# A change to a kernel

A Trainium2 kernel in Tile. Each change is traced through the code before it is run; then its result is given, and at the end why.

## The inputs

From the reference program:

~~~python
D_MODEL = 1024
BATCH = 1
SEQ = 256
DEPTH = 2
PLE_DIM = 256
D_FF = 2816
D_RNN = D_MODEL
RNN_BLOCKS = 16
RNN_BW = D_RNN // RNN_BLOCKS
CONV_W = 4
RG_C = 8.0
N_HEADS = 8
HEAD_DIM = 128
D_ATTN = N_HEADS * HEAD_DIM
Q_BLOCK = 128
N_IN = 2 * D_RNN + 3 * D_ATTN + N_HEADS + 2 * D_MODEL
EPS = 1e-6
GRID_W = 64
CTX_LEN = 256
CONV_WIDTH = 31
CONV_PAD = (CONV_WIDTH - 1) // 2
N_Q_HEADS = 16
N_KV_HEADS = 4
HEAD_DIM_2 = 64
WINDOW = 128
BLOCK = 128
ROPE_BASE = 10000.0
NORM_EPS = 1e-6
N_MOD = 9
N_CONV_LAYERS = (DEPTH + 1) // 2
N_ATTN_LAYERS = DEPTH // 2
Q_DIM = N_Q_HEADS * HEAD_DIM_2
KV_DIM = N_KV_HEADS * HEAD_DIM_2
_drawn_inputs = setup_inputs
def setup_inputs(seed=0):
    out = dict(first_inputs(seed))
    for name, value in second_inputs(seed + 1).items():
        if name != "x":
            out[name + "_2"] = value
    return out
def setup_inputs(seed=0):
    import zlib
    import numpy as np
    out = dict(_drawn_inputs(seed))
    spreads = {}
    factors = {'merge_b': 8.0,
     'rg_ba': 24.613,
     'rg_bx': 8.0,
     'q_norm': 5.802,
     'k_norm': 6.455,
     'ple_norm': 4.62,
     'ple_b_gate': 8.0,
     'conv_pw1_b_2': 8.0,
     'conv_dw_b_2': 5.441,
     'conv_ln_g_2': 2.688,
     'conv_ln_b_2': 7.131,
     'conv_pw2_b_2': 4.57,
     'attn_sink_2': 8.0}
    for name, (base, spread) in spreads.items():
        noise = np.random.default_rng([zlib.crc32(name.encode()), seed]).standard_normal(out[name].shape)
        drawn = base * np.exp(spread * noise) if base else spread * noise
        out[name] = __import__('jax').numpy.asarray(drawn.astype(out[name].dtype))
    for name, factor in factors.items():
        out[name] = (out[name] * factor).astype(out[name].dtype)
    return out
~~~

## The kernel

This version passes the check below. Parts that the changes do not touch are left out, as marked.

~~~python
import math
from contextlib import ExitStack, nullcontext
import numpy as np
import concourse.bass as bass
from concourse import mybir
from concourse._compat import with_exitstack
F32 = mybir.dt.float32
F32R = mybir.dt.float32r
BF16 = mybir.dt.bfloat16
AF = mybir.ActivationFunctionType
ALU = mybir.AluOpType
AX = mybir.AxisListType
PSUM = bass.MemoryType.PSUM
P = 128
D = 1024
KT = 8
S = 256
FF = 2816
FT = 22
EPS = 1e-6
NEG = -1.0e30
RG_C = 8.0
CONVW = 31
CPAD = 15
NPE = 12
BG_IN = 2.2
BG_OUT = 2.6
BG_PLE = 3.0
BG_X = 18.0
ADA_X = 0
ADA_J = 4
WARM = 14
BG_0 = 8.0
RPS = 2
ADA_F = 3
AHEAD = 8
LATE = (7, 8)
NT256 = 6
NT512 = 4
WB = 5
NBIG = 13
ULEN = S + 2 * CPAD
_VSPEC = []
for _l in range(2):
    _VSPEC += [
        (f"ffn1_norm{_l}", 8), (f"mix_norm{_l}", 8), (f"merge_b{_l}", 16), (f"conv_w{_l}", 32),
        (f"conv_b{_l}", 8), (f"rg_ba{_l}", 8), (f"rg_bx{_l}", 8), (f"q_norm{_l}", 1),
        (f"k_norm{_l}", 1), (f"f_b{_l}", 1), (f"ffn2_norm{_l}", 8), (f"ple_norm{_l}", 8),
        (f"ple_b{_l}", 8),
    ]
_VSPEC += [("lam", 16), ("final_norm", 8), ("final_g", 8), ("c", 8), ("c_ctx", 8)]
_VSPEC += [(f"norm_g{_l}", 24) for _l in range(2)]
_VSPEC += [("pw1_b", 16), ("dw_w", 248), ("dw_b", 8), ("ln_g", 8), ("ln_b", 8), ("pw2_b", 8), ("sink", 16)]
_VSPEC += [(f"ada_b{_l}", 72) for _l in range(2)]
VOFF = {}
NV = 0
for _n, _w in _VSPEC:
    VOFF[_n] = (NV, _w)
    NV += _w
NVS = VOFF["ada_b0"][0]
_CSPEC = [("ident", 128), ("tri", 128), ("triT", 128), ("sel", 32), ("oneh", 8), ("rot", 128), ("cos", 256), ("sin", 256)]
COFF = {}
NC_ = 0
for _n, _w in _CSPEC:
    COFF[_n] = (NC_, _w)
    NC_ += _w
def _constants():
    c = np.zeros((P, NC_), np.float32)
    def put(n, a):
        o, w = COFF[n]
        c[: a.shape[0], o : o + w] = a
    i = np.arange(P)
    put("ident", np.eye(P, dtype=np.float32))
    put("tri", np.where(i[None, :] <= i[:, None], 0.0, NEG).astype(np.float32))
    put("triT", np.where(i[:, None] <= i[None, :], 0.0, NEG).astype(np.float32))
    d = i % 64
    half = (d // 16) % 2
    partner = np.where(half == 0, i + 16, i - 16)
    rot = np.zeros((P, P), np.float32)
    rot[partner, i] = 1.0
# ... lines 81 to 86 left out
    put("cos", np.cos(ang).astype(np.float32))
    put("sin", (np.sin(ang) * np.where(half == 0, -1.0, 1.0)[:, None]).astype(np.float32))
    put("sel", np.tile(np.eye(32, dtype=np.float32), (4, 1)))
    oh = np.zeros((40, 8), np.float32)
# ... lines 91 to 94 left out
def _lay_ffin(w):
    return w.reshape(KT, P, 2, FT, P).transpose(3, 1, 2, 0, 4).reshape(FT, P, 2 * KT * P)
def _lay_ffout(w):
    return w.reshape(FT, P, KT, P).transpose(2, 1, 0, 3).reshape(KT, P, FT * P)
def _lay_cols(w, width):
    n = w.shape[1] // width
    return w.reshape(KT, P, n, width).transpose(2, 1, 0, 3).reshape(n, P, KT * width)
def _lay_ws(w):
    n = w.shape[1] // (2 * P)
    return w.reshape(KT, P, n, 2, P).transpose(2, 1, 3, 0, 4).reshape(n, P, 2 * KT * P)
def _col(v):
    return v.reshape(-1, P).T
def layout(inputs):
# ... lines 108 to 113 left out
    def put(n, x):
        o, w = VOFF[n]
        vec[: x.shape[0], o : o + w] = x
# ... lines 117 to 172 left out
    wq = w[:, :1024].reshape(1024, 16, 64)[:, heads].reshape(1024, 1024)
    out["aq"] = _lay_ws(wq)
    out["ak"] = _lay_ws(w[:, 1024:1280])
    out["av"] = _lay_cols(w[:, 1280:1536], 256)
    wo = a["attn_w_o_2"][0].reshape(16, 64, 1024)[heads].reshape(1024, 1024)
    out["ao"] = _lay_ws(wo)
    return {k: np.ascontiguousarray(v) for k, v in out.items()}
@with_exitstack
def tile_body(ctx, tc, I, out, stop=None, dbg=None):
    nc = tc.nc
    V, A, G, T = nc.vector, nc.scalar, nc.gpsimd, nc.tensor
    cp = ctx.enter_context(tc.tile_pool(name="cp", bufs=1))
    wp = ctx.enter_context(tc.tile_pool(name="wp", bufs=WB))
    big = ctx.enter_context(tc.tile_pool(name="big", bufs=NBIG))
    tp = ctx.enter_context(tc.tile_pool(name="tp", bufs=2))
    sp = ctx.enter_context(tc.tile_pool(name="sp", bufs=8))
    pm = ctx.enter_context(tc.tile_pool(name="pm", bufs=4, space=PSUM))
    pst = ctx.enter_context(tc.tile_pool(name="pst", bufs=3, space=PSUM))
    pad = ctx.enter_context(tc.tile_pool(name="pad", bufs=1, space=PSUM))
    uid = [0]
    def nm(s):
        uid[0] += 1
        return f"{s}_{uid[0]}"
    X = cp.tile([P, KT, 2 * S], F32, tag="X", name="X")
    vec = cp.tile([P, NVS], F32, tag="vec", name="vec")
    ones = cp.tile([P, P], F32, tag="ones", name="ones")
    V.memset(ones, 1.0)
    nc.sync.dma_start(vec[:, 0:8], I["vec"][:, 0:8])
    raw0 = wp.tile([P, 2048], F32, tag="wraw", name="wraw0", bufs=2)
    for h in range(2):
        for k in range(4 * h, 4 * h + 4, 2):
            nc.sync.dma_start(X[:, k : k + 2, 0:S], I["x0"][:, k : k + 2, :])
        nc.sync.dma_start(raw0[:, h * 1024 : (h + 1) * 1024], I["fi_a0"][0, :, h * 1024 : (h + 1) * 1024])
    def vc(n, j=0, w=1):
        return vec[:, VOFF[n][0] + j : VOFF[n][0] + j + w]
    mhalf = cp.tile([P, 8], F32, tag="mhalf", name="mhalf")
    V.memset(mhalf, -0.5)
    ident = cp.tile([P, P], F32, tag="ident", name="ident")
    sel = cp.tile([P, 32], F32, tag="sel", name="sel")
    identb = cp.tile([P, P], BF16, tag="identb", name="identb")
    tri = cp.tile([P, P], BF16, tag="trib", name="trib")
    triT = cp.tile([P, P], BF16, tag="triTb", name="triTb")
    oneh = cp.tile([40, 8], F32R, tag="onehr", name="onehr")
    def constants():
        nc.sync.dma_start(vec[:, 8:], I["vec"][:, 8:NVS])
        t = bigt([P, NC_])
        nc.sync.dma_start(t, I["cst"])
        c = lambda n: t[:, COFF[n][0] : COFF[n][0] + COFF[n][1]]
        V.tensor_copy(ident, c("ident"))
        V.tensor_copy(sel, c("sel"))
        V.tensor_copy(identb, c("ident"))
        V.tensor_copy(tri, c("tri"))
        V.tensor_copy(triT, c("triT"))
        V.tensor_copy(oneh, c("oneh")[:40])
    newest = [None, None]
    class Chunk:
        def __init__(self, src, E=2048, raw=None):
            if raw is None:
                raw = wp.tile([P, 2048], F32, tag="wraw", name=nm("wraw"), bufs=2)
                newest[0] = nc.sync.dma_start(raw[:, :E], src).ins
            self.p = []
            for o in range(0, E, 1024):
                e = min(1024, E - o)
                hi = wp.tile([P, 1024], F32R, tag="whi", name=nm("whi"))
                lo = wp.tile([P, 1024], F32R, tag="wlo", name=nm("wlo"))
                A.copy(hi[:, :e], raw[:, o : o + e])
                V.tensor_sub(lo[:, :e], raw[:, o : o + e], hi[:, :e])
                self.p.append((hi, lo))
        def __call__(self, t, w=P):
            hi, lo = self.p[t * w // 1024]
            o = t * w % 1024
            return hi[:, o : o + w], lo[:, o : o + w]
    load = Chunk
    def mm3(o, wh, wl, xh, xl, start, stop):
        T.matmul(o, wh, xh, start=start, stop=False)
        T.matmul(o, wh, xl, start=False, stop=False)
        newest[1] = T.matmul(o, wl, xh, start=False, stop=stop).ins
        return newest[1]
    def after(ins):
        return tc.issue_after(ins) if ins is not None else nullcontext()
    def ps(tag="mm"):
        pool = {"mm": pm, "st": pst, "ad": pad}[tag]
        return pool.tile([P, 512], F32, tag=tag, name=nm("ps" + tag))
    def tmp(w=S, tag=None, dt=F32, bufs=None):
        if tag is None:
            return tp.tile([P, w], dt, tag=f"t{w}", name=nm("tmp"), bufs=NT256 if w == S else NT512)
        return tp.tile([P, w], dt, tag=tag, name=nm("tmp"), bufs=bufs)
    def sm(w=2):
        return sp.tile([P, 8], F32, tag="sm", name=nm("sm"))[:, :w]
    def bigt(shape, dt=F32):
        n = 1
        for s_ in shape[1:]:
            n *= s_
        t = big.tile([P, 2048], dt, tag="big", name=nm("big"))[:, :n]
        if len(shape) == 3:
            t = t.rearrange("p (a b) -> p a b", a=shape[1])
        elif len(shape) == 4:
            t = t.rearrange("p (a b c) -> p a b c", a=shape[1], b=shape[2])
        return t
    class Sq:
        def __init__(self):
            self.n, self.last = 0, []
        def add(self, src):
            if self.n == 0:
                self.acc = tmp(S, "acc", bufs=4)
                G.tensor_tensor(out=self.acc, in0=src, in1=src, op=ALU.mult)
            elif self.n >= KT - 2:
                self.last.append(tmp())
                A.activation(self.last[-1], src, AF.Square)
            else:
                q = tmp()
                G.tensor_tensor(out=q, in0=src, in1=src, op=ALU.mult)
                G.tensor_tensor(out=self.acc, in0=self.acc, in1=q, op=ALU.add)
            self.n += 1
    def rs_cols(sq, inv, eps):
        p_ = ps("st")
        for i, q in enumerate([sq.acc] + sq.last):
            for m in range(2):
                T.matmul(p_[:, m : m + 1], q[:, m * P : (m + 1) * P], ones[:, 0:1], start=i == 0 and m == 0, stop=i == 2 and m == 1)
        return rs_psum(p_, inv, eps)
    def rs_psum(p_, inv, eps):
        v = sm()
        V.tensor_scalar(v, p_[:, 0:2], inv, eps, ALU.mult, ALU.add)
        r = sm()
        G.tensor_tensor(out=r, in0=v, in1=mhalf[:, 0:2], op=ALU.pow)
        return r
    def bcast(r):
        p_ = ps("st")
        for m in range(2):
            T.matmul(p_[:, m * P : (m + 1) * P], r[:, m : m + 1].to_broadcast([P, P]), ident, start=True, stop=True)
        R = tmp(S, "R")
        A.copy(R, p_[:, 0:S])
        return p_[:, 0:S], R
    def stt(o, a, s, b, op0, op1):
        V.scalar_tensor_tensor(o, a, s, b, op0, op1)
    def split(hi, lo, src):
        A.copy(hi, src)
        V.tensor_sub(lo, src, hi)
    class Pre:
        def __init__(self, gain):
            self.gain = gain
            self.h = None
        def add(self, n):
            if self.h is None:
                self.h = bigt([P, KT, S], F32R)
                self.l = bigt([P, KT, S], F32R)
                self.sq = Sq()
            x = X[:, n, 0:S]
            g = vc(self.gain, n)
            A.activation(self.h[:, n, :], x, AF.Copy, scale=g)
            stt(self.l[:, n, :], x, g, self.h[:, n, :], ALU.mult, ALU.subtract)
            self.sq.add(x)
        def done(self):
            self.r = rs_cols(self.sq, 1.0 / D, EPS)
            self.R = bcast(self.r)[1]
            self.Rb = self.R[:, None, :].to_broadcast([P, 2, S])
    def v2(ap):
        return ap.rearrange("p (a b) -> p a b", a=2)
    def gemm_pair(W, hh, hl):
        b = ps()
        ks = [(j, k) for j in range(2) for k in range(KT - 1)] + [(j, KT - 1) for j in range(2)]
        for j, k in ks:
            mm3(b[:, j * S : (j + 1) * S], *W(j * KT + k), hh[:, k, :], hl[:, k, :], j == 0 and k == 0, j == 1 and k == KT - 1)
        return b
    def ffn1st(pre, fi, fo, after, hook, first=None):
# ... lines 338 to 340 left out
        for f in range(FT):
            b = gemm_pair(first if first and f == 0 else load(I[fi][f]), pre.h, pre.l)
            t = tmp(512)
            V.tensor_tensor(out=v2(t), in0=v2(b), in1=pre.Rb, op=ALU.mult)
# ... lines 345 to 350 left out
        for n in range(KT):
            b = ps()
            for r in range(2):
                W = load(I[fo][n, :, r * 11 * P : (r + 1) * 11 * P], 11 * P)
# ... lines 355 to 358 left out
            stt(x, b[:, 0:S], 0.5, x, ALU.mult, ALU.add)
            after.add(n)
            hook("out", n)
    def softplus_table():
        c2 = cp.tile([P, 16], F32, tag="c2", name="c2")
# ... lines 364 to 367 left out
        A.activation(t, ab, AF.Tanh, scale=1.0 / 32)
# ... lines 369 to 371 left out
        V.tensor_tensor(out=e, in0=e, in1=d, op=ALU.mult)
# ... lines 373 to 376 left out
        V.tensor_tensor(out=e, in0=e, in1=d, op=ALU.mult)
        atanh2(c2, e, t, d)
        V.tensor_scalar(d, lam, -1.0, 0.0, ALU.mult, ALU.max)
        V.tensor_tensor(out=c2, in0=c2, in1=d, op=ALU.add)
        V.tensor_scalar(c2, c2, 2.0, None, ALU.mult)
        m2 = cp.tile([P, 16], F32, tag="m2", name="m2")
        V.tensor_scalar(m2, c2, -2.0, None, ALU.mult)
        return c2, m2
    def atanh2(o, w, z, h):
        V.tensor_tensor(out=z, in0=w, in1=w, op=ALU.mult)
        V.tensor_scalar(h, z, 2.0 / 15, None, ALU.mult)
        for c in (13, 11, 9, 7, 5, 3):
            stt(h, h, 2.0 / c, z, ALU.add, ALU.mult)
        stt(o, h, 2.0, w, ALU.add, ALU.mult)
    def mix(l, pre, after):
        pre.done()
        hh, hl, R, Rb, r = pre.h, pre.l, pre.R, pre.Rb, pre.r
        iv = sm()
        V.tensor_tensor(out=iv, in0=r, in1=r, op=ALU.mult)
        V.reciprocal(iv, iv)
        em = sp.tile([P, 2], F32, tag="em", name=nm("em"), bufs=1)
        V.tensor_scalar(em, iv, EPS, None, ALU.mult)
        rk = sp.tile([P, 2], F32, tag="rk", name=nm("rk"), bufs=1)
# ... lines 400 to 404 left out
        split(fh, fl, fr)
        pf = ps("st")
        for k in range(KT):
            mm3(pf[:8, 0:S], fh[:, k * 8 : k * 8 + 8], fl[:, k * 8 : k * 8 + 8], hh[:, k, :], hl[:, k, :], k == 0, k == KT - 1)
        f1, f2, f3, f4 = [tmp()[:8] for i in range(4)]
        V.tensor_tensor(out=f1, in0=pf[:8, 0:S], in1=R[:8], op=ALU.mult)
        V.tensor_scalar(f1, f1, vec[:8, VOFF[f"f_b{l}"][0] : VOFF[f"f_b{l}"][0] + 1], None, ALU.add)
        stt(f2, f1, -1.0, f1, ALU.mult, ALU.max)
        A.activation(f2, f2, AF.Tanh, scale=0.5)
# ... lines 414 to 416 left out
        V.tensor_tensor(out=f2, in0=f2, in1=f3, op=ALU.mult)
        atanh2(f2, f2, f3, f4)
        V.tensor_scalar(f1, f1, 0.0, None, ALU.min)
        V.tensor_tensor(out=f2, in0=f2, in1=f1, op=ALU.subtract)
        V.tensor_tensor_scan(f1, ones[:8, 0:1].to_broadcast([8, S]), f2, 0.0, ALU.mult, ALU.add)
        dc = tp.tile([40, S], F32R, tag="dc", name=nm("dc"), bufs=1)
        V.tensor_scalar(dc, ones[:40, 0:1].to_broadcast([40, S]), 0.0, None, ALU.mult)
        A.copy(dc[0:8], f1)
        V.tensor_tensor(out=f3, in0=f1, in1=dc[0:8], op=ALU.subtract)
        A.copy(dc[32:40], f3)
        rgw = bigt([P, 2048])
# ... lines 428 to 431 left out
        at = bigt([P, KT, S])
        hb_a = sp.tile([P, 8], F32, tag="hba", name=nm("hba"), bufs=1)
        hb_x = sp.tile([P, 8], F32, tag="hbx", name=nm("hbx"), bufs=1)
        hmb = sp.tile([P, 16], F32, tag="hmb", name=nm("hmb"), bufs=1)
# ... lines 436 to 438 left out
        def lru_front(n):
            y, t_ = xb[:, n, :], th[:, n, :]
            V.tensor_scalar(y, rx[:, n, :], vc(f"conv_w{l}", n * 4 + 3), vc(f"conv_b{l}", n), ALU.mult, ALU.add)
            for j in range(1, 4):
                stt(y[:, j:], rx[:, n, 0 : S - j], vc(f"conv_w{l}", n * 4 + 3 - j), y[:, j:], ALU.mult, ALU.add)
            b = ps("st")
            for j in range(2):
                T.matmul(b[:, j * S : (j + 1) * S], rgw[:, (j * KT + n) * P : (j * KT + n + 1) * P], y, start=True, stop=True)
            ta, ti, d = tmp(), tmp(), tmp()
            A.activation(ta, b[:, 0:S], AF.Tanh, bias=hb_a[:, n : n + 1], scale=0.5)
            A.activation(ti, b[:, S:512], AF.Tanh, bias=hb_x[:, n : n + 1], scale=0.5)
            c, m = c2[:, l * 8 + n : l * 8 + n + 1], m2[:, l * 8 + n : l * 8 + n + 1]
            A.activation(t_, ta, AF.Tanh, bias=c, scale=c)
            A.activation(d, ta, AF.Exp, bias=m, scale=m)
            A.activation(d, d, AF.Copy, scale=0.5, bias=0.5)
            stt(ta, t_, 1.0, d, ALU.add, ALU.mult)
# ... lines 455 to 458 left out
        def lru_back(n):
            u, t_ = xb[:, n, :], th[:, n, :]
            stt(u, u, -1.0, t_, ALU.mult, ALU.mult)
            V.tensor_tensor_scan(t_, at[:, n, :], u, 0.0, ALU.mult, ALU.add)
        for c in range(4):
            b = gemm_pair(load(I[f"rx{l}"][c]), hh, hl)
            for j in range(2):
                V.tensor_tensor(out=rx[:, 2 * c + j, :], in0=b[:, j * S : (j + 1) * S], in1=R, op=ALU.mult)
        qT = bigt([P, KT, S])
        kT = bigt([P, KT, S])
        vt = bigt([P, 2, D])
        def gemm_tok(W):
            b = ps()
            for m in range(2):
                for k in range(KT):
                    hx, lx = hh[:, k, m * P : (m + 1) * P], hl[:, k, m * P : (m + 1) * P]
                    mm3(b[:, m * S : (m + 1) * S], hx, lx, *W(k, S), k == 0, k == KT - 1)
            return b
        def qk(c, dst, gain):
            b = gemm_tok(load(I[f"qkv{l}"][c]))
            ss = sm(4)
            for j in range(4):
                jk = tmp()[:, :P]
                A.activation(jk, b[:, j * P : (j + 1) * P], AF.Square, accum_out=ss[:, j : j + 1])
            v = sm(4)
            for m in range(2):
                V.tensor_scalar(v[:, 2 * m : 2 * m + 2], ss[:, 2 * m : 2 * m + 2], 1.0 / P, em[:, m : m + 1], ALU.mult, ALU.add)
            f = sm(4)
            G.tensor_tensor(out=f, in0=v, in1=mhalf[:, 0:4], op=ALU.pow)
            y = tmp(512)
            for j in range(4):
                V.tensor_scalar(y[:, j * P : (j + 1) * P], b[:, j * P : (j + 1) * P], f[:, j : j + 1], None, ALU.mult)
            pt = ps("st")
            for j in range(4):
                m, hd = j // 2, j % 2
                T.transpose(pt[:, hd * S + m * P : hd * S + (m + 1) * P], y[:, j * P : (j + 1) * P], ident)
            h0 = 2 * (c % 4)
            o = dst[:, h0 : h0 + 2, :].rearrange("p a b -> p (a b)")
            A.activation(o, pt, AF.Copy, scale=gain)
        qg = sp.tile([P, 1], F32, tag="qg", name=nm("qg"), bufs=1)
        V.tensor_scalar(qg, vc(f"q_norm{l}"), 1.0 / math.sqrt(128.0), None, ALU.mult)
        for c in range(8, 12):
            b = gemm_tok(load(I[f"qkv{l}"][c]))
            for m in range(2):
                A.activation(vt[:, m, (c - 8) * S : (c - 7) * S], b[:, m * S : (m + 1) * S], AF.Copy, scale=rk[:, m : m + 1])
            lru_front(c - 8)
        for c in range(4, 8):
            qk(c, kT, vc(f"k_norm{l}"))
            lru_front(c)
        for c in range(4):
# ... lines 509 to 516 left out
            s = ps("st")
# ... lines 518 to 535 left out
            pt = ps("st")
# ... lines 537 to 547 left out
        def rgate(c):
            b = gemm_pair(load(I[f"rgate{l}"][c]), hh, hl)
            t = tmp(512)
            V.tensor_tensor(out=v2(t), in0=v2(b), in1=Rb, op=ALU.mult)
            A.activation(t, t, AF.Gelu_apprx_tanh)
            g = ya[:, 2 * c : 2 * c + 2, :].rearrange("p a b -> p (a b)")
            V.tensor_tensor(out=g, in0=g, in1=t, op=ALU.mult)
            split(yh[:, 2 * c : 2 * c + 2, :].rearrange("p a b -> p (a b)"), yl[:, 2 * c : 2 * c + 2, :].rearrange("p a b -> p (a b)"), g)
        tg = [bigt([P, KT, S]), bigt([P, KT, S])]
        def mgate(i, c):
            b = gemm_pair(load(I[("ga", "gb")[i] + str(l)][c]), hh, hl)
            t = tmp(512)
            V.tensor_tensor(out=v2(t), in0=v2(b), in1=Rb, op=ALU.mult)
            for j in range(2):
                n = 2 * c + j
                A.activation(tg[i][:, n, :], t[:, j * S : (j + 1) * S], AF.Tanh, bias=hmb[:, i * 8 + n : i * 8 + n + 1], scale=0.5)
# ... lines 564 to 578 left out
        for c in range(4):
            b = gemm_pair(load(I[f"wrnn{l}"][c]), yh, yl)
            g0 = tg[0][:, 2 * c : 2 * c + 2, :].rearrange("p a b -> p (a b)")
            g1 = tg[1][:, 2 * c : 2 * c + 2, :].rearrange("p a b -> p (a b)")
# ... lines 583 to 585 left out
        for c in range(4):
            b = gemm_pair(load(I[f"wo{l}"][c]), mh, ml)
            for j in range(2):
                x = X[:, 2 * c + j, 0:S]
                stt(x, b[:, j * S : (j + 1) * S], 0.5, x, ALU.mult, ALU.add)
                after.add(2 * c + j)
    def ple(l, pre, after, hook):
        pre.done()
# ... lines 594 to 598 left out
        hb = sp.tile([P, 8], F32, tag="hba", name=nm("hba"), bufs=1)
        V.tensor_scalar(hb, vc(f"ple_b{l}", 0, 8), 0.5, None, ALU.mult)
        W = load(I[f"pp{l}"])
# ... lines 602 to 608 left out
        for c in range(4):
            b = gemm_pair(load(I[f"pg{l}"][c]), pre.h, pre.l)
            t = tmp(512)
            V.tensor_tensor(out=v2(t), in0=v2(b), in1=pre.Rb, op=ALU.mult)
            for j in range(2):
# ... lines 614 to 618 left out
                stt(x, tj, 0.5, x, ALU.mult, ALU.add)
                after.add(n)
            hook("ple", c)
    mods = cp.tile([P, 2, 72, 2], F32, tag="mods", name="mods")
    cs = cp.tile([P, KT, 48], F32, tag="cs", name="cs")
    def ada(l, g):
        p_ = ps("ad")
        for b in range(9):
            for h in range(2):
                raw = bigt([P, 2048])
                with after(newest[0]):
                    nc.sync.dma_start(raw, I[f"ada{l}"][9 * g + b, h])
                yield
                with after(newest[1]):
                    for q in range(4):
                        T.matmul(p_[32 * q : 32 * q + 32, :], cs[:, 4 * h + q, 16 - 2 * b : 48 - 2 * b], raw[:, q * 512 : (q + 1) * 512], start=b == 0 and h == 0, stop=b == 8 and h == 1, tile_position=(0, 32 * q))
# ... lines 635 to 638 left out
        nc.sync.dma_start(bias, I["vec"][:, o : o + 36])
        q = ps("st")
        for j in range(4):
            T.matmul(q[:, 32 * j : 32 * j + 32], row[:, j * P : (j + 1) * P], sel, start=True, stop=True)
            m = mods[:, l, 36 * g : 36 * g + 36, :].rearrange("p (b j) s -> p j b s", j=4)[:, j]
            ab = bias.rearrange("p (b j) -> p j b", j=4)[:, j, :, None].to_broadcast([P, 9, 2])
# ... lines 645 to 647 left out
    def filler(n, keep=0):
        while n and len(todo) > keep:
            n -= 1
            if next(todo[0], 1):
                todo.pop(0)
                n += 1
    class Closing:
        def __init__(self):
            self.sq, self.gq = Sq(), Sq()
        def add(self, n):
            x = X[:, n, 0:S]
            self.sq.add(x)
            g = vc("final_norm", n)
            if n == 0:
                self.ga = tmp(S, "acc", bufs=4)
                A.activation(self.ga, x, AF.Square, scale=g)
            else:
                q = tmp()
                A.activation(q, x, AF.Square, scale=g)
                V.tensor_tensor(out=self.ga, in0=self.ga, in1=q, op=ALU.add)
        def cols(self):
            r1 = rs_cols(self.sq, 1.0 / D, EPS)
            p_ = ps("st")
            for m in range(2):
                T.matmul(p_[:, m : m + 1], self.ga[:, m * P : (m + 1) * P], ones[:, 0:1], start=True, stop=True)
            v, r12 = sm(), sm()
            V.tensor_tensor(out=v, in0=r1, in1=r1, op=ALU.mult)
            stt(v, p_[:, 0:2], 1.0 / D, v, ALU.mult, ALU.mult)
            V.tensor_scalar(v, v, EPS, None, ALU.add)
            G.tensor_tensor(out=r12, in0=v, in1=mhalf[:, 0:2], op=ALU.pow)
            V.tensor_tensor(out=r12, in0=r12, in1=r1, op=ALU.mult)
            return r1, r12
    def col(s):
        return slice(s * S, (s + 1) * S)
    def prepare(l):
        for i in range(3):
            sc = mods[:, l, 24 * i + 8 : 24 * i + 16, :]
            stt(sc, sc, 1.0, vc(f"norm_g{l}", 8 * i, 8)[:, :, None].to_broadcast([P, 8, 2]), ALU.add, ALU.mult)
            if i != 1:
                gt = mods[:, l, 24 * i + 16 : 24 * i + 24, :]
                V.tensor_scalar(gt, gt, 0.5, None, ALU.mult)
    def mod(l, i, what, n, s):
        j = 24 * i + 8 * what + n
        return mods[:, l, j, s : s + 1]
    class Act:
        def __init__(self, nt=KT, streams=(0, 1)):
            w = S * len(streams)
            self.o, self.per = streams[0] * S, 2048 // w
            self.hs, self.ls = [[bigt([P, self.per, w], F32R) for _ in range(-(-nt // self.per))] for _ in range(2)]
        def h(self, n, c):
            return self.hs[n // self.per][:, n % self.per, c.start - self.o : c.stop - self.o]
        def l(self, n, c):
            return self.ls[n // self.per][:, n % self.per, c.start - self.o : c.stop - self.o]
    def modnorm(l, i, s, r, H, gain=None):
        Rs = bcast(r)
        for n in range(KT):
            t = tmp()
            g = mod(l, i, 1, n, s) if gain is None else gain[:, n : n + 1]
            stt(t, X[:, n, col(s)], g, Rs[n >= RPS], ALU.mult, ALU.mult)
            A.activation(H.h(n, col(s)), t, AF.Identity, bias=mod(l, i, 0, n, s))
            stt(H.l(n, col(s)), t, mod(l, i, 0, n, s), H.h(n, col(s)), ALU.add, ALU.subtract)
    class After:
        def __init__(self):
            self.sq = [Sq(), Sq()]
        def add(self, n, s):
            self.sq[s].add(X[:, n, col(s)])
        def r(self, s):
            return rs_cols(self.sq[s], 1.0 / D, EPS)
    BOTH = slice(0, 2 * S)
    def pair_s(Ws, H, s, tag="mm"):
        bs = [ps(tag) for _ in Ws]
        js = [(i, j) for i in range(len(Ws)) for j in range(2)]
        order = [(k, q) for k in range(KT) for q in js] if len(Ws) > 1 else [(k, q) for q in js for k in range(KT)]
        for k, (i, j) in order:
            mm3(bs[i][:, j * S : (j + 1) * S], *Ws[i](j * KT + k), H.h(k, col(s)), H.l(k, col(s)), k == 0 and j == 0, k == KT - 1 and j == 1)
        return bs
    def pair_j(W, H):
        bs = [ps(), ps()]
        for j, b in enumerate(bs):
            for k in range(KT):
                mm3(b, *W(j * KT + k), H.h(k, BOTH), H.l(k, BOTH), k == 0, k == KT - 1)
        return bs
    def no_hook(*_):
        pass
    class Feed:
        def __init__(self, l, i, fi, fo):
            self.l, self.i, self.fi, self.fo = l, i, I[fi], I[fo]
        def ins(self, a, f0, f1, H, streams, hook=no_hook, f=None):
            both = len(streams) == 2
            f = f0 if f is None else f
            def use(f, c, g, u):
                t = tmp(512)[:, : c.stop - c.start] if both else tmp()
                A.activation(t, g, AF.Silu)
                V.tensor_tensor(out=t, in0=t, in1=u, op=ALU.mult)
                split(a.h(f - f0, c), a.l(f - f0, c), t)
            while f < f1:
                m = 2 if f == 0 and f1 > 1 else 1
                if m == 2 or not both:
                    Ws = [load(self.fi[f + q]) for q in range(m)]
                    for s in streams[::-1]:
                        for q, b in enumerate(pair_s(Ws, H, s)):
                            use(f + q, col(s), b[:, 0:S], b[:, S:512])
                else:
                    use(f, BOTH, *pair_j(load(self.fi[f]), H))
                f += m
                hook("in", f)
        def outs(self, a, f0, f1, streams, after=None, hook=no_hook, tail=None):
            both = len(streams) == 2
            nf = f1 - f0
            cuts = [(0, nf)] if nf <= 16 else [(0, 11), (11, nf)]
            n = 0
            while n < KT:
                m = 2 if n == 6 and after and both else 1
                Ws = [[load(self.fo[n + e, :, (f0 + p) * P : (f0 + q) * P], (q - p) * P) for p, q in cuts] for e in range(m)]
                for c in [BOTH] if both and m == 1 else [col(s) for s in streams[::-1]]:
                    for e in range(m):
                        b = ps()
                        for j in range(nf):
                            W, o = (Ws[e][0], 0) if j < cuts[0][1] else (Ws[e][1], cuts[1][0])
                            mm3(b[:, 0 : c.stop - c.start], *W(j - o), a.h(j, c), a.l(j, c), j == 0, j == nf - 1)
                        for s in streams[::-1]:
                            if c.start <= s * S < c.stop:
                                x = X[:, n + e, col(s)]
                                stt(x, b[:, s * S - c.start : s * S - c.start + S], mod(self.l, self.i, 2, n + e, s), x, ALU.mult, ALU.add)
                                if after:
                                    after.add(n + e, s)
                    if m == 2 and tail and c.start:
                        tail()
                n += m
                hook("out", n)
        def run(self, H, after, streams, hook=no_hook, tail=None):
            cut = (0, 11, FT) if len(streams) == 2 else (0, FT)
            for f0, f1 in zip(cut, cut[1:]):
                a = Act(f1 - f0, streams)
                self.ins(a, f0, f1, H, streams, hook)
                self.outs(a, f0, f1, streams, after if f1 == FT else None, hook, tail)
    class Conformer:
        def __init__(self, l, s, npe):
            self.l, self.s, self.npe = l, s, npe
            self.C = bigt([P, KT, S])
        def front(self, H):
            s, npe = self.s, self.npe
            self.acc = tmp(S, "acc", bufs=4)
            U = {}
            Uhl = bigt([P, 3, 2, ULEN], F32R) if npe else None
            self.marks = marks = {}
            def head(n):
                with after(marks.get(n - 2)):
                    b = pair_s([load(I["pw1"][n])], H, s)[0]
                t = tmp()
                A.activation(t, b[:, S:512], AF.Sigmoid, bias=vc("pw1_b", 8 + n))
                u = U[n] = tp.tile([P, ULEN], F32, tag="U", name=nm("U"), bufs=2)
# ... lines 800 to 806 left out
                whl = sp.tile([P, 2, npe], F32, tag="whl", name=nm("whl"), bufs=2)
                dw = vc("dw_w", n * CONVW, npe)
                A.copy(whl[:, 0].bitcast(F32R), dw)
                V.tensor_tensor(out=whl[:, 1], in0=dw, in1=whl[:, 0], op=ALU.subtract)
                pc = ps("st")
                for j in range(npe):
                    dg = tp.tile([P, 2, P], F32R, tag="t256", name=nm("dg"), bufs=NT256)
                    A.activation(dg[:, 0, :], ident, AF.Copy, scale=whl[:, 0, j : j + 1])
                    G.tensor_scalar(dg[:, 1, :], ident, whl[:, 1, j : j + 1], None, ALU.mult)
                    marks[n] = mm3(pc[:, 0:S], dg[:, 0, :], dg[:, 1, :], Us[:, 0, j : j + S], Us[:, 1, j : j + S], j == 0, j == npe - 1)
                A.activation(self.C[:, n, :], pc[:, 0:S], AF.Identity, bias=vc("dw_b", n))
# ... lines 818 to 834 left out
        def norm(self):
            s, C = self.s, self.C
            p_ = ps("st")
            T.matmul(p_[:, 0:S], ones, self.acc, start=True, stop=False)
            self.marks[KT] = T.matmul(p_[:, 0:S], ones, C[:, KT - 1, :], start=False, stop=True).ins
            mu = tmp()
            A.activation(mu, p_[:, 0:S], AF.Copy, scale=1.0 / D)
            pv = ps("st")
            for n in range(KT):
                c = C[:, n, :]
                V.tensor_tensor(out=c, in0=c, in1=mu, op=ALU.subtract)
                q = tmp()
                A.activation(q, c, AF.Square)
                for m in range(2):
                    T.matmul(pv[:, m : m + 1], q[:, m * P : (m + 1) * P], ones[:, 0:1], start=n == 0 and m == 0, stop=n == KT - 1 and m == 1)
            R = bcast(rs_psum(pv, 1.0 / D, EPS))[1]
            self.Z = Act(KT, (s,))
            for n in range(KT):
                c = C[:, n, :]
                stt(c, c, vc("ln_g", n), R, ALU.mult, ALU.mult)
                A.activation(c, c, AF.Silu, bias=vc("ln_b", n))
                split(self.Z.h(n, col(s)), self.Z.l(n, col(s)), c)
        def back(self, after, parts=((0, 1), (2,), (3,))):
            l, s = self.l, self.s
            for cs_ in parts:
                for c, b in zip(cs_, pair_s([load(I["pw2"][c]) for c in cs_], self.Z, s)):
                    for j in range(2):
                        n = 2 * c + j
                        t = tmp()
                        A.activation(t, b[:, j * S : (j + 1) * S], AF.Identity, scale=mod(l, 1, 2, n, s), bias=bg2[:, n, s : s + 1])
                        x = X[:, n, col(s)]
                        V.tensor_tensor(out=x, in0=x, in1=t, op=ALU.add)
                        after.add(n, s)
    def attend(l, H, after):
        xs = col(0)
        aux = big.tile([P, 2048], F32, tag="big", name=nm("big"))
        nc.sync.dma_start(aux[:, 0:640], I["cst"][:, COFF["rot"][0] :])
        rot, cos, sin = aux[:, 0:P], aux[:, P : P + S], aux[:, P + S : 640]
        kT = aux[:, 640:1664].rearrange("p (a b) -> p a b", a=2)
        half = (slice(0, 64), slice(64, P))
        vt = bigt([P, 4, 256])
        Wv, Wk = load(I["av"][0]), load(I["ak"][0])
        def keys_values(h):
            b = ps()
            for m in range(2):
                tb = slice((2 * h + m) * P, (2 * h + m + 1) * P)
                for k in range(KT):
                    mm3(b[:, m * S : (m + 1) * S], H.h(k, tb), H.l(k, tb), *Wv(k, S), k == 0, k == KT - 1)
            A.copy(vt[:, 2 * h : 2 * h + 2, :].rearrange("p a b -> p (a b)"), b)
            return pair_s([Wk], H, h)[0]
        b = keys_values(1)
        for t in range(2):
            A.copy(kT[:, t, P : 3 * P], b[:, t * S : (t + 1) * S])
        def rope(dst, src, scale):
            t, u = tmp(512), tmp(512)
            A.activation(t, src, AF.Copy, scale=scale)
            pr = ps("st")
            T.matmul(pr, rot, t, start=True, stop=True)
            G.tensor_tensor(out=v2(t), in0=v2(t), in1=cos[:, None, :].to_broadcast([P, 2, S]), op=ALU.mult)
            V.tensor_tensor(out=v2(u), in0=v2(pr), in1=sin[:, None, :].to_broadcast([P, 2, S]), op=ALU.mult)
            r = lambda x: x.rearrange("p (a b c) -> p a b c", a=2, b=2)
            V.tensor_tensor(out=dst, in0=r(t), in1=r(u), op=ALU.add)
        rope(kT.rearrange("p a (b c) -> p a b c", c=P)[:, :, ::3, :], keys_values(0), 1.0)
        kh = bigt([P, 2, 2, 512], F32R)
        kl = bigt([P, 2, 512], F32R)
        for t in range(2):
            for f in range(2):
                for to in (f, 1 - f):
                    A.copy(kh[half[to], t, f, :], kT[half[f], t])
                V.tensor_tensor(out=kl[half[f], t], in0=kT[half[f], t], in1=kh[half[f], t, f, :], op=ALU.subtract)
        qs = [bigt([P, KT, S], F32R) for _ in range(2)]
        o = Act(KT, (0,))
        heads = [h for t in range(8) for h in (8 * (t // 4) + t % 4, 8 * (t // 4) + 4 + t % 4)]
        def queries(c):
            b = pair_s([load(I["aq"][c])], H, 0, "st" if c == 3 else "mm")[0]
            q = tmp(512)
            rope(q.rearrange("p (a b c) -> p a b c", a=2, b=2), b, 0.125)
            q = v2(q)
            for f in range(2):
                n = slice(2 * c, 2 * c + 2)
                A.copy(qs[f][half[f], n, :], q[half[f]])
                V.tensor_tensor(out=qs[f][half[1 - f], n, :], in0=q[half[f]], in1=qs[f][half[f], n, :], op=ALU.subtract)
        def scores(h):
            t, f = h // 2, h % 2
            sink = vc("sink", heads[h])
            mx, su, es, ng = sm(), sm(), sm(), sm()
            ss, pr = [], []
            for qb in range(2):
                m = slice(3 * P, 4 * P) if qb == 0 else slice(0, P)
                qc = slice(qb * P, (qb + 1) * P)
                b = ps("mm")
                T.matmul(b, qs[f][:, t, qc], kh[:, t // 4, f, :], start=True, stop=False)
                T.matmul(b[:, m], identb, tri if qb == 0 else triT, start=False, stop=False)
                T.matmul(b, qs[f][half[f], t, qc], kl[half[f], t // 4, :], start=False, stop=True)
                V.tensor_reduce(mx[:, qb : qb + 1], b, AX.X, ALU.max)
                ss.append(b)
            V.tensor_scalar(ng, mx, sink, -1.0, ALU.max, ALU.mult)
            yield
            for qb in range(2):
                pr.append(tmp(512))
                A.activation(pr[qb], ss[qb], AF.Exp, bias=ng[:, qb : qb + 1], accum_out=su[:, qb : qb + 1])
            A.activation(es, ng, AF.Exp, bias=sink)
            yield
            V.tensor_tensor(out=su, in0=su, in1=es, op=ALU.add)
            V.reciprocal(su, su)
            for qb in range(2):
                V.tensor_scalar(pr[qb], pr[qb], su[:, qb : qb + 1], None, ALU.mult)
            yield pr
        def turn(pr, pp):
            for hk in range(2):
                pt = ps("st")
                for kb in range(2):
                    for qb in range(2):
                        T.transpose(pt[:, kb * S + qb * P : kb * S + (qb + 1) * P], pr[qb][:, (2 * hk + kb) * P : (2 * hk + kb + 1) * P], ident)
                A.copy(pp[:, hk, :], pt)
        def values(t, pair):
            ob = ps("ad")
            for kb in range(4):
                for f in range(2):
                    kv = 2 * (t // 4) + f
                    T.matmul(ob[half[f], 0:S], vt[:, (0, 2, 3, 1)[kb], kv * 64 : kv * 64 + 64], pair[f][:, kb // 2, (kb % 2) * S : (kb % 2 + 1) * S], start=kb == 0, stop=kb == 3, tile_position=(0, 64 * f))
            split(o.h(t, xs), o.l(t, xs), ob[:, xs])
        queries(0)
        queries(1)
        queries(2)
        N = 2 * KT
        g = {h: scores(h) for h in range(N)}
        for h in range(2):
            next(g[h])
        queries(3)
        next(g[0])
        next(g[1])
        pr = next(g[0])
        for h in range(N):
            if h + 2 < N:
                next(g[h + 2])
            nx = next(g[h + 1]) if h + 1 < N else None
            if h % 2 == 0:
                pp = bigt([P, 2, 2, 512])
            turn(pr, pp[:, h % 2])
            if h + 2 < N:
                next(g[h + 2])
            if h % 2:
                values(h // 2, [pp[:, 0], pp[:, 1]])
            pr = nx
        for c in range(4):
            b = pair_s([load(I["ao"][c])], o, 0)[0]
            for j in range(2):
                n = 2 * c + j
                x = X[:, n, xs]
                stt(x, b[:, j * S : (j + 1) * S], mod(l, 1, 2, n, 0), x, ALU.mult, ALU.add)
                after.add(n, 0)
    def dump(s=0):
        for n in range(KT):
            nc.sync.dma_start(out[:, n, :], X[:, n, col(s)])
    warm = pst.tile([P, 512], F32, tag="st", name="warm")
    A.activation(sm(1), ones[:, 0:1], AF.Silu)
    for _ in range(WARM):
        T.matmul(warm[:, 0:P], ones, ones, start=True, stop=True)
    pre = Pre("ffn1_norm0")
    for n in range(KT):
        pre.add(n)
    first = Chunk(None, raw=raw0)
    constants()
    V.memset(cs, 0.0)
    for j, n in enumerate(("c", "c_ctx")):
        A.activation(cs[:, :, 16 + j], vc(n, 0, 8), AF.Silu)
    c2, m2 = softplus_table()
    class Background:
        def __init__(self):
            self.q, self.credit = [], 0.0
        def run(self, us):
            self.credit += us
            while self.q and self.credit > 0:
                c = next(self.q[0], None)
                if c is None:
                    self.q.pop(0)
                else:
                    self.credit -= c
            if not self.q:
                self.credit = 0.0
    back = Background()
    SLACK = {"in": BG_IN, "out": BG_OUT, "ple": BG_PLE}
    def hook_ada(kind, i):
        if i % 3 < 2 if kind == "in" else i % 2:
            filler(1, keep=2)
    def hook_b0(kind, i):
        hook_ada(kind, i)
        if (kind, i) == ("in", 3):
            nc.sync.dma_start(X[:, :, S : 2 * S], I["ctx0"])
        if (kind, i) == ("in", 7):
            c = After()
            for n in range(KT):
                c.add(n, 1)
            V.tensor_copy(rctx, c.r(1))
    def hook_bg(kind, i):
        back.run(SLACK[kind])
    def hook_x(kind, i):
        back.run(SLACK[kind])
        if kind == "out" and i > KT - ADA_X:
            filler(1)
    def ctx_norm(cv):
        cv.norm()
        yield 10.0
    rctx = sp.tile([P, 2], F32, tag="rctx", name="rctx", bufs=1)
    bg2 = cp.tile([P, 8, 2], F32, tag="bg2", name="bg2")
    for l in range(2):
        p1 = Pre(f"mix_norm{l}")
        ffn1st(pre, f"fi_a{l}", f"fo_a{l}", p1, hook_bg if l else hook_ada, None if l else first)
        if stop == f"ffn1_{l}":
            return dump()
# ... lines 1046 to 1049 left out
        p3 = Pre(f"ple_norm{l}")
        ffn1st(p2, f"fi_b{l}", f"fo_b{l}", p3, hook_bg if l else hook_b0)
        if stop == f"ffn2_{l}":
            return dump()
        pre = Closing() if l else Pre("ffn1_norm1")
        if l == 0:
            filler(99, keep=2)
            prepare(0)
            V.tensor_tensor(out=bg2, in0=mods[:, 0, 40:48, :], in1=vc("pw2_b", 0, 8)[:, :, None].to_broadcast([P, 8, 2]), op=ALU.mult)
            H = Act(KT, (1,))
# ... lines 1060 to 1063 left out
        if l == 0:
# ... lines 1065 to 1068 left out
            H = Act(KT, (1,))
# ... lines 1070 to 1072 left out
    H = Act(KT, (0,))
    r1, r12 = pre.cols()
    gg = sp.tile([P, 8], F32, tag="gg", name="gg", bufs=1)
    V.tensor_tensor(out=gg, in0=vc("final_norm", 0, 8), in1=mods[:, 0, 8:16, 0], op=ALU.mult)
    modnorm(0, 0, 0, r12, H, gain=gg)
    R = bcast(r1)[1]
# ... lines 1079 to 1090 left out
    H = Act(KT, (0,))
# ... lines 1092 to 1102 left out
    for f in range(AHEAD):
# ... lines 1104 to 1110 left out
        elif late == 0:
            back.run(1e9)
            cx.norm()
        with after(cx.marks[LATE[late]] if late >= 0 else None):
            ff.ins(a, 0, f + 1, Hc, (1,), f=f)
    filler(left)
    cx.back(nxt)
    if stop in ("b2mid_0", "b2midc_0"):
        return dump("c" in stop)
    H = Act()
    modnorm(0, 2, 0, nxt.r(0), H)
    modnorm(0, 2, 1, rctx, H)
    nxt = After()
    ff.ins(a, 0, AHEAD, H, (0,))
    hook = lambda *_: filler(1)
    ff.outs(a, 0, AHEAD, (0, 1), None, hook)
    a = Act(FT - AHEAD)
    ff.ins(a, AHEAD, FT, H, (0, 1), hook)
    filler(99)
    prepare(1)
    H = Act()
# ... lines 1132 to 1135 left out
    cur = After()
    H2 = []
    def tail():
        H2.append(Act())
        modnorm(1, 1, 1, cur.r(1), H2[0])
    Feed(1, 0, "fi_c1", "fo_c1").run(H, cur, (0, 1), tail=tail)
    if stop in ("b2ffn1_1", "b2ffn1c_1"):
        return dump("c" in stop)
    H = H2[0]
    modnorm(1, 1, 0, cur.r(0), H)
    nxt = After()
    attend(1, H, nxt)
    if stop == "b2mid_1":
        return dump()
    H = Act(KT, (0,))
    modnorm(1, 2, 0, nxt.r(0), H)
    nxt = After()
    Feed(1, 2, "fi_d1", "fo_d1").run(H, nxt, (0,))
    R = bcast(nxt.r(0))[0]
    for n in range(KT):
        x = X[:, n, col(0)]
        stt(x, x, vc("final_g", n), R, ALU.mult, ALU.mult)
        if n % 2:
            nc.sync.dma_start(out[:, n - 1 : n + 1, :], X[:, n - 1 : n + 1, col(0)])
_OUT = (P, KT, S)
def kernel(**inputs):
    import concourse.bacc as _bacc
    import concourse.tile as _tile
    from concourse.bass_utils import run_bass_kernel_spmd as _run
    arrays = layout(inputs)
    nc = _bacc.Bacc("TRN2", target_bir_lowering=False, num_devices=1)
    I = {n: nc.dram_tensor(n, a.shape, mybir.dt.from_np(a.dtype), kind="ExternalInput").ap() for n, a in arrays.items()}
    out = nc.dram_tensor("out", _OUT, F32, kind="ExternalOutput").ap()
    with _tile.TileContext(nc, schedule_with_timeline_sim=True) as tc:
        tile_body(tc, I, out)
    r = _run(nc, [arrays], core_ids=[0])
    o = r.results[0]["out"]
    return np.ascontiguousarray(o.transpose(2, 1, 0).reshape(1, S, D))
~~~

## The check

Each version is built for the chip and then run in the instruction-level simulator with its race detector on. The run must end, and the outputs must be finite and agree with the reference within bounds. A version can fail by a data race, a semaphore race, a deadlock, NaN or inf, wrong values, a read of memory that it has not written, or a refusal by the build. The simulator fills memory that was never written with NaN and refuses most reads of bytes that still belong to an earlier tile. Tile gives a tile its slot at its first write; tiles of one tag take their slots in the order in which the code first writes them, while other ready work may be reordered; a deadlock over slots is found when the kernel is built.

## Change 1, to the kernel above

~~~diff
--- before.py
+++ after.py
@@ -36,7 +36,7 @@
 AHEAD = 8
 LATE = (7, 8)
 NT256 = 6
-NT512 = 4
+NT512 = 7
 WB = 5
 NBIG = 13
 ULEN = S + 2 * CPAD
@@ -211,8 +211,10 @@
     sel = cp.tile([P, 32], F32, tag="sel", name="sel")
     identb = cp.tile([P, P], BF16, tag="identb", name="identb")
     tri = cp.tile([P, P], BF16, tag="trib", name="trib")
-    triT = cp.tile([P, P], BF16, tag="triTb", name="triTb")
     oneh = cp.tile([40, 8], F32R, tag="onehr", name="onehr")
+    identr = cp.tile([P, P], F32R, tag="identr", name="identr")
+    trir = cp.tile([P, P], F32R, tag="trir", name="trir")
+    triTr = cp.tile([P, P], F32R, tag="triTr", name="triTr")
     def constants():
         nc.sync.dma_start(vec[:, 8:], I["vec"][:, 8:NVS])
         t = bigt([P, NC_])
@@ -222,7 +224,9 @@
         V.tensor_copy(sel, c("sel"))
         V.tensor_copy(identb, c("ident"))
         V.tensor_copy(tri, c("tri"))
-        V.tensor_copy(triT, c("triT"))
+        V.tensor_copy(identr, c("ident"))
+        V.tensor_copy(trir, c("tri"))
+        V.tensor_copy(triTr, c("triT"))
         V.tensor_copy(oneh, c("oneh")[:40])
     newest = [None, None]
     class Chunk:
@@ -865,6 +869,7 @@
                         x = X[:, n, col(s)]
                         V.tensor_tensor(out=x, in0=x, in1=t, op=ALU.add)
                         after.add(n, s)
+    after_ = after
     def attend(l, H, after):
         xs = col(0)
         aux = big.tile([P, 2048], F32, tag="big", name=nm("big"))
@@ -872,6 +877,9 @@
         rot, cos, sin = aux[:, 0:P], aux[:, P : P + S], aux[:, P + S : 640]
         kT = aux[:, 640:1664].rearrange("p (a b) -> p a b", a=2)
         half = (slice(0, 64), slice(64, P))
+        kl = bigt([P, 2, 2, 512], F32R)
+        G.memset(kl.bitcast(F32), 0.0)
+        A.activation(sm(1), ones[:, 0:1], AF.Exp)
         vt = bigt([P, 4, 256])
         Wv, Wk = load(I["av"][0]), load(I["ak"][0])
         def keys_values(h):
@@ -896,17 +904,16 @@
             V.tensor_tensor(out=dst, in0=r(t), in1=r(u), op=ALU.add)
         rope(kT.rearrange("p a (b c) -> p a b c", c=P)[:, :, ::3, :], keys_values(0), 1.0)
         kh = bigt([P, 2, 2, 512], F32R)
-        kl = bigt([P, 2, 512], F32R)
         for t in range(2):
             for f in range(2):
                 for to in (f, 1 - f):
                     A.copy(kh[half[to], t, f, :], kT[half[f], t])
-                V.tensor_tensor(out=kl[half[f], t], in0=kT[half[f], t], in1=kh[half[f], t, f, :], op=ALU.subtract)
+                V.tensor_tensor(out=kl[half[f], t, f, :], in0=kT[half[f], t], in1=kh[half[f], t, f, :], op=ALU.subtract)
         qs = [bigt([P, KT, S], F32R) for _ in range(2)]
         o = Act(KT, (0,))
         heads = [h for t in range(8) for h in (8 * (t // 4) + t % 4, 8 * (t // 4) + 4 + t % 4)]
         def queries(c):
-            b = pair_s([load(I["aq"][c])], H, 0, "st" if c == 3 else "mm")[0]
+            b = pair_s([load(I["aq"][c])], H, 0)[0]
             q = tmp(512)
             rope(q.rearrange("p (a b c) -> p a b c", a=2, b=2), b, 0.125)
             q = v2(q)
@@ -914,6 +921,7 @@
                 n = slice(2 * c, 2 * c + 2)
                 A.copy(qs[f][half[f], n, :], q[half[f]])
                 V.tensor_tensor(out=qs[f][half[1 - f], n, :], in0=q[half[f]], in1=qs[f][half[f], n, :], op=ALU.subtract)
+        last = {}
         def scores(h):
             t, f = h // 2, h % 2
             sink = vc("sink", heads[h])
@@ -924,8 +932,8 @@
                 qc = slice(qb * P, (qb + 1) * P)
                 b = ps("mm")
                 T.matmul(b, qs[f][:, t, qc], kh[:, t // 4, f, :], start=True, stop=False)
-                T.matmul(b[:, m], identb, tri if qb == 0 else triT, start=False, stop=False)
-                T.matmul(b, qs[f][half[f], t, qc], kl[half[f], t // 4, :], start=False, stop=True)
+                T.matmul(b, qs[f][:, t, qc], kl[:, t // 4, f, :], start=False, stop=False)
+                T.matmul(b[:, m], identr, trir if qb == 0 else triTr, start=False, stop=True)
                 V.tensor_reduce(mx[:, qb : qb + 1], b, AX.X, ALU.max)
                 ss.append(b)
             V.tensor_scalar(ng, mx, sink, -1.0, ALU.max, ALU.mult)
@@ -938,7 +946,7 @@
             V.tensor_tensor(out=su, in0=su, in1=es, op=ALU.add)
             V.reciprocal(su, su)
             for qb in range(2):
-                V.tensor_scalar(pr[qb], pr[qb], su[:, qb : qb + 1], None, ALU.mult)
+                last[h] = V.tensor_scalar(pr[qb], pr[qb], su[:, qb : qb + 1], None, ALU.mult).ins
             yield pr
         def turn(pr, pp):
             for hk in range(2):
@@ -956,13 +964,12 @@
             split(o.h(t, xs), o.l(t, xs), ob[:, xs])
         queries(0)
         queries(1)
-        queries(2)
         N = 2 * KT
         g = {h: scores(h) for h in range(N)}
         for h in range(2):
             next(g[h])
-        queries(3)
         next(g[0])
+        queries(2)
         next(g[1])
         pr = next(g[0])
         for h in range(N):
@@ -971,6 +978,8 @@
             nx = next(g[h + 1]) if h + 1 < N else None
             if h % 2 == 0:
                 pp = bigt([P, 2, 2, 512])
+            if h == 3:
+                queries(3)
             turn(pr, pp[:, h % 2])
             if h + 2 < N:
                 next(g[h + 2])
@@ -978,7 +987,9 @@
                 values(h // 2, [pp[:, 0], pp[:, 1]])
             pr = nx
         for c in range(4):
-            b = pair_s([load(I["ao"][c])], o, 0)[0]
+            with after_(last[11 + c]):
+                W = load(I["ao"][c])
+            b = pair_s([W], o, 0)[0]
             for j in range(2):
                 n = 2 * c + j
                 x = X[:, n, xs]
@@ -1163,7 +1174,7 @@
     import concourse.tile as _tile
     from concourse.bass_utils import run_bass_kernel_spmd as _run
     arrays = layout(inputs)
-    nc = _bacc.Bacc("TRN2", target_bir_lowering=False, num_devices=1)
+    nc = _bacc.Bacc("TRN2", target_bir_lowering=False, num_devices=1, dynamic_dma_scratch_size=1024)
     I = {n: nc.dram_tensor(n, a.shape, mybir.dt.from_np(a.dtype), kind="ExternalInput").ap() for n, a in arrays.items()}
     out = nc.dram_tensor("out", _OUT, F32, kind="ExternalOutput").ap()
     with _tile.TileContext(nc, schedule_with_timeline_sim=True) as tc:
~~~

### Trace

1. Hunks in order.
- `NT512` 4 to 7: tag `t512` in `tp`, three more 2 KiB slots.
- `triT` (bf16) removed; `identr`, `trir`, `triTr` ([128,128] F32R) added in `cp` and filled in `constants`.
- `after_ = after`: alias of the helper, since `attend` has a parameter named `after`.
- `kl` moves to the top of `attend`, becomes [P,2,2,512] F32R, zeroed by `G.memset` through an F32 view; a dummy Exp is added.
- The `kl` write gains index `f`.
- `queries` always uses tag `mm`.
- Score matmuls reordered; the `kl` matmul uses all 128 partitions; the mask matmul is F32R and last.
- `last[h]` recorded; `queries(2)` and `queries(3)` moved later; `ao` loads issued after `last[11 + c]`.
- `dynamic_dma_scratch_size=1024`.

2. SBUF space per partition, in bytes, before the change. `NVS` = 2×130 + 48 + 48 + 312 = 668, so `vec` is 2672, about 2688 padded.
- `cp`: X 16384, vec 2688, ones 512, mhalf 32, ident 512, sel 128, identb/tri/triT 768, oneh 32, c2/m2 128, mods 1152, cs 1536, bg2 64: 23936.
- `wp`: wraw 16384, whi 20480, wlo 20480: 57344.
- `big`: 13×8192 = 106496.
- `tp`: t256 6144, t512 8192, acc 4096, R 2048, dc 1024, U 2×1152 = 2304: 23808.
- `sp`: sm 256, small tags about 500, whl 192: about 950, plus tags in left-out lines.

The sum is about 212534. The Trainium skill, "SBUF — State Buffer", gives 224 KiB active and about 208 KiB (212992) after the 16 KiB descriptor scratch, so the old version just fits. The change adds 6144 + 1536 − 256 = 7424, giving about 219958. With a scratch of 1024 bytes the limit is 229376 − 1024 = 228352, leaving about 8 KiB. The printed lines issue DMAs only from `nc.sync`, so no printed line uses the software rings. Space closes, provided the argument shrinks the reserve as named.

3. Is any name left dangling? `triT` has no printed reader left; the attention lines of `mix` are left out and may use `identb` and `tri`, which remain. `trir` and `triTr` are written in `constants()` long before `attend`. `last[11..14]` are all set: the third stage of `g[h + 1]` runs for h = 0..14, so heads 1..15 are recorded before the `ao` loop. `with after_(last[...])` names a VectorE instruction, so it only queues the `V.tensor_sub` of `load` behind it. That subtraction is traced later anyway, so no backward edge forms.

4. Score values. For head (t, f), `qs[f]` holds q-hi on `half[f]` and q-lo on `half[1 - f]`. `kh[:, t // 4, f, :]` holds k-hi on both halves: hi·hi + lo·hi. `kl[:, t // 4, f, :]` holds k-lo on `half[f]` and zero on the other half: hi·lo + lo·0. The sum equals the old three terms. The written index `kl[half[f], t, f, :]` with t in 0..1 matches the read `t // 4`. The mask add of 0 or −1e30 onto `b[:, m]` follows `start=True` over the whole bank, so it accumulates. `stop=True` now sits on a 128-column matmul; the Trainium skill, "PSUM — Partial Sum Buffer", says the last flag acts like no flag. The arithmetic is unchanged.

5. Is the memset legal for an F32R matmul operand? Half of `kl` is written only by `G.memset(kl.bitcast(F32), 0.0)`, an F32-typed write, and is then read as the F32R moving operand. Every other F32R operand in the printed code has an F32R-typed writer. The F32R tile `dc` is zeroed by `V.tensor_scalar(dc, ..., 0.0, None, ALU.mult)` rather than a memset, and `whl[:, 0].bitcast(F32R)` is used to round. This suggests a builder rule about rounded producers, but the Trainium skill does not say. It stays open as a possible refusal. Ordering of the memset before the VectorE writes and the matmul reads comes from Tile's tracking of the tile.

6. `mm` slots (4 banks), prologue. `queries(0)` and `queries(1)` each take one bank and free it at `A.activation(t, src, AF.Copy, ...)`. First stages of heads 0 and 1 take four banks. `next(g[0])` traces the Exps of head 0, which free two. `queries(2)` then needs one of them; the Exps of head 0 depend on `ng`, two `t512` slots and nothing later. `next(g[1])` frees head 1's two. No wait points forward.

7. `mm` slots, loop. At h = 0, head 2's first stage takes two banks, and its Exps are traced later in the same trip, after `turn`. At h = 3, head 5's two banks are live when `queries(3)` asks for a third. Head 4's banks were freed by Exps traced in trip 2. Three of four banks are in use, so the move from `st` to `mm` fits. The last first stage is head 15 at h = 13.

8. Are queries written before scores read them? Head h reads `qs[f][:, h // 2, :]`, and `queries(c)` writes n = 2c, 2c+1, serving heads 4c..4c+3. Head 8 (t = 4) starts at h = 6, after `queries(2)`. Head 12 (t = 6) starts at h = 10, after `queries(3)` at h = 3. Heads 0..7 need only `queries(0)` and `queries(1)`. Each read has its writer earlier in the trace.

9. `t512` slots (7). At `queries(2)`: `pr` of head 0 (2) plus q, t, u (3) makes 5; head 1's `pr` brings 7 at most. At h = 3: `pr` of head 3 (2, turned after `queries(3)`), `pr` of head 4 (2), plus three: exactly 7. `pr` of head 2 was freed by `turn` in trip 2. First writes go t, u, q, each finding a slot. Head 5's `pr` is traced after `turn` of head 3, which frees two. The count meets the new constant with nothing spare, but it does not exceed it.

10. `sm` slots (8). A head holds mx, ng from stage one, su, es from stage two. At a first stage of h+2, head h+1 holds su and es (mx and ng already read), and head h is finished. In the prologue heads 0 and 1 hold at most 8. `queries` uses no `sm`. The dummy Exp tile is written and has no reader, so it frees at once.

11. `big` slots (13). H takes 4 (two hi, two lo). Early: aux, kl, vt = 7. Then kh, and qs×2 = 10, with aux live until `queries(3)` reads `cos` and `sin` at h = 3. `pp` is first written at h = 0 (11) and `o` hi and lo at h = 1 (13). The `pp` of h = 2 needs a fourteenth tile; the first `pp` is freed by `values(0)` in trip 1, whose matmuls need only the `ad` bank and not `o`. At h = 1 the count is 13 exactly. At h = 2 the new `pp` takes the freed slot. H and aux free after h = 3. `X` is not in `big`, and the activations of the preceding `Feed.run` are dead. It fits with no margin.

12. Weights. `load(I["aq"][3])` takes `whi`/`wlo` slots freed by earlier matmuls. The `ao` chunks take 8 against `WB` = 5; c = 2, 3 wait for `pair_s` of earlier chunks, which need only `o`, finished by instructions traced earlier. No cycle is certain.

13. Weighing. No race, unwritten read or value error appears, and the slot counts close at their limits (7 of 7, 13 of 13). The riskiest new access is the full-partition read of `kl`, closed for contents by the `G.memset` line. Ranked doubts: a build refusal over the F32-typed memset or the scratch argument, then a slot deadlock. Neither follows from a printed line, so the forecast is a pass.

Verdict before the run: it passes the check (chance of passing: 62 in 100).

### Result

The version passed the check. It also gave the right result on a Trainium2 chip.

## Why change 1 passed

A near version deadlocked:

~~~text
DeadlockException: Deadlock detected!
Tile wraw_4326_31121 (needed by I-31122, InstDMACopy from kernel.py::236) is waiting for a slot of tag 'wraw' of pool 'wp' (bufs=2); all of that tag's slots are held by wraw_4310_30988, wraw_4318_31054.
Tile tmp_4186_30488 (needed by I-30490, InstActivation from kernel.py::898) is waiting for a slot of tag 't512' of pool 'tp' (bufs=4); all of that tag's slots are held by tmp_4159_30356, tmp_4160_30358, tmp_4171_30404, tmp_4172_30406.
[cut]
~~~

From that version to this one:

~~~diff
--- before.py
+++ after.py
@@ -37,5 +37,5 @@
 LATE = (7, 8)
 NT256 = 6
-NT512 = 4
+NT512 = 7
 WB = 5
 NBIG = 13
~~~

The place that deadlocked is tag `t512` at `if h == 3: queries(3)`. The `pr` pairs of heads 3 and 4 hold four slots there, and `rope` with its caller needs `t`, `u` and `q`: 2 + 2 + 3 = 7. `NT512 = 7` covers it without a wait on `turn`.

With `bufs=4` the message shows this spot. Counting `nm()` calls, `tmp_4159`/`tmp_4160` and `tmp_4171`/`tmp_4172` are the `pr` pairs of heads 3 and 4. `tmp_4186`, needed by I-30490, is `t` in `A.activation(t, src, AF.Copy, scale=scale)` of `queries(3)`.

The deciding rule comes from the check's statement, not from a skill page: tiles of one tag are first written in code order. Head 3's slots free only in `turn`, whose `pt = ps("st")` follows `rope`'s `pr = ps("st")`, and that matmul needs `t`. `t` waits on `turn` and `turn` waits on `t`. The message is cut, so this second edge is the likely one. The `wraw` wait is likely downstream, in the `ao` loads.

In the original kernel `queries(3)` ran before any head's `pr` existed, so three of four slots sufficed. Five or six slots: not run.

The trace in hindsight. Step 9 decided it: its count of 7 at h = 3 is the spot the near version's message names.

Step 2 is false in "2×130 + 48 + 48 + 312 = 668". Each layer sums to 115, so `NVS` = 638 and `vec` is 2552 bytes, about 2560 padded. With its other terms kept, the totals become about 212406 and 219830, the second still under 228352. Its "small tags about 500" is too high for the printed code: the printed `bufs=1` tags of `sp` come to 288 bytes, and only left-out lines could add more.

The pass settles both open doubts: the build accepted the F32-typed `G.memset` of `kl` (step 5) and the scratch argument. Step 2 rested on a guess about that argument and on tags in left-out lines. Step 3 rested on the left-out attention lines of `mix`.

To carry over. When a call that takes tiles of a tag is moved into a pipelined loop, count that tag's live tiles at the new call site against `bufs`. Check also whether the instructions that free the held slots need a tile of another tag that is first written after one the moved call writes.
